# A change to a kernel

A Trainium2 kernel in Tile. Each change is traced through the code before it is run; then its result is given, and at the end why.

## The inputs

From the reference program:

~~~python
D_MODEL = 2048
BATCH = 1
SEQ = 512
DEPTH = 1
CHUNK = 64
EPS = 1e-6
MIN_FORGET = 1e-30
A_VAL = 128
A_KEY = 128
A_VW = D_MODEL // 2
A_HEADS = A_VW // A_VAL
A_KW = A_HEADS * A_KEY
B_WIDTH = D_MODEL // 2
B_WINDOWS = (2, 4, 8, 16)
B_GROUPS = len(B_WINDOWS)
B_GW = B_WIDTH // B_GROUPS
IN_SIZES = (A_KW, A_KW, A_VW, A_VW, B_WIDTH, B_WIDTH, D_MODEL, D_MODEL)
IN_COLS = sum(IN_SIZES)
IN_SPLITS = [int(v) for v in np.cumsum(IN_SIZES)[:-1]]
kernel_name = "hybrid_hgrn2_pool_gated_trunk"
_drawn_inputs = setup_inputs
def setup_inputs(seed: int = 0) -> dict:
    key = jax.random.key(seed)
    ks = jax.random.split(key, 16)
    nrm = jax.random.normal
    f32 = jnp.float32
    return {
        "x": nrm(ks[0], (BATCH, SEQ, D_MODEL), f32),
        "c": nrm(ks[1], (BATCH, D_MODEL), f32),
        "w_ada": nrm(ks[2], (DEPTH, D_MODEL, 3 * D_MODEL), f32) * (0.5 * D_MODEL ** -0.5),
        "b_ada": nrm(ks[3], (DEPTH, 3 * D_MODEL), f32) * 0.02,
        "norm_pre": 1.0 + 0.1 * nrm(ks[4], (DEPTH, D_MODEL), f32),
        "norm_post": 1.0 + 0.1 * nrm(ks[5], (DEPTH, D_MODEL), f32),
        "w_in": nrm(ks[6], (DEPTH, D_MODEL, IN_COLS), f32) * D_MODEL ** -0.5,
        "lower_bounds": nrm(ks[7], (DEPTH, A_KW), f32),
        "hgrn_norm": 1.0 + 0.1 * nrm(ks[8], (DEPTH, A_VW), f32),
        "pool_w": nrm(ks[9], (DEPTH, B_GROUPS, B_GW, B_GW), f32) * B_GW ** -0.5,
        "pool_scale": 1.0 + 0.1 * nrm(ks[10], (DEPTH, B_WIDTH), f32),
        "w_proj_a": nrm(ks[11], (DEPTH, A_VW, D_MODEL), f32) * A_VW ** -0.5,
        "w_proj_b": nrm(ks[12], (DEPTH, B_WIDTH, D_MODEL), f32) * B_WIDTH ** -0.5,
        "w_out": nrm(ks[13], (DEPTH, D_MODEL, D_MODEL), f32) * D_MODEL ** -0.5,
    }
def setup_inputs(seed=0):
    import zlib
    import numpy as np
    out = dict(_drawn_inputs(seed))
    spreads = {}
    factors = {}
    for name, (base, spread) in spreads.items():
        noise = np.random.default_rng([zlib.crc32(name.encode()), seed]).standard_normal(out[name].shape)
        drawn = base * np.exp(spread * noise) if base else spread * noise
        out[name] = __import__('jax').numpy.asarray(drawn.astype(out[name].dtype))
    for name, factor in factors.items():
        out[name] = (out[name] * factor).astype(out[name].dtype)
    return out
~~~

## The kernel

This version passes the check below. Lines that stand in the diff are not repeated here, as marked.

~~~python
# ... lines 1 to 4 stand in the diff
from concourse.masks import make_identity
from concourse._compat import with_exitstack
F32 = mybir.dt.float32
F32R = mybir.dt.float32r
I32 = mybir.dt.int32
AF = mybir.ActivationFunctionType
ALU = mybir.AluOpType
P = 128
D = 2048
S = 512
KT = D // P
TT = S // P
NH = 8
EPS = 1e-6
# ... lines 19 to 24 stand in the diff
@with_exitstack
def trunk(ctx, tc, x, c, w_ada, b_ada, norm_pre, norm_post, w_in, lower_bounds, hgrn_norm,
          pool_w, pool_scale, w_proj_a, w_proj_b, w_out, out):
    nc = tc.nc
    x, w_ada, w_in, out = x[0], w_ada[0], w_in[0], out[0]
    pool_w, w_proj_a, w_proj_b, w_out = pool_w[0], w_proj_a[0], w_proj_b[0], w_out[0]
    const = ctx.enter_context(tc.tile_pool(name="const", bufs=1))
    act = ctx.enter_context(tc.tile_pool(name="act", bufs=1))
    ring = ctx.enter_context(tc.tile_pool(name="ring", bufs=1))
    small = ctx.enter_context(tc.tile_pool(name="small", bufs=2))
    dram = ctx.enter_context(tc.tile_pool(name="dram", bufs=1, space=bass.MemoryType.DRAM))
    ps = ctx.enter_context(tc.tile_pool(name="ps", bufs=4, space=bass.MemoryType.PSUM))
    pg = ctx.enter_context(tc.tile_pool(name="pg", bufs=4, space=bass.MemoryType.PSUM))
    def t_h(name, dt=F32R):
        return act.tile([P, S], dt, tag="h", bufs=32, name=name)
    def t_s(name, dt=F32):
        return act.tile([P, S], dt, tag="s", bufs=32, name=name)
    def t_w(name, n=S, dt=F32):
        return act.tile([P, 528], dt, tag="w", bufs=10, name=name)[:, :n]
    def t_ps(name):
        return ps.tile([P, S], F32, tag="ps", name=name)
    def t_pg(name):
        return pg.tile([P, S], F32, tag="pg", name=name)
    last_load = [None]
    def load(dst, src):
        if last_load[0] is None:
            d = nc.sync.dma_start(dst, src)
        else:
            with tc.issue_after(last_load[0]):
# ... lines 54 to 61 stand in the diff
    nc.vector.memset(ones, 1.0)
    ones_v = const.tile([P, P], F32R, name="ones_v")
    nc.vector.tensor_scalar(ones_v, ones, 1.0 / P, None, op0=ALU.mult)
    eps_t = const.tile([P, 1], F32, name="eps_t")
    nc.vector.memset(eps_t, EPS)
    scan_mask = const.tile([P, S], F32, name="scan_mask")
    nc.vector.memset(scan_mask, 1.0)
    nc.vector.memset(scan_mask.rearrange("p (c t) -> p c t", t=CH)[:, :, 0:1], 0.0)
# ... lines 70 to 78 stand in the diff
                                pattern=[[-step, nb], [0, m]], channel_multiplier=1)
# ... lines 80 to 89 stand in the diff
        (R_C, R_NP, c), (R_NP, R_SH, norm_pre), (R_SH, R_LB, b_ada[:, 0:2 * D]),
        (R_LB, R_HN, lower_bounds), (R_HN, R_PS, hgrn_norm), (R_PS, NR, pool_scale),
    ):
        nc.scalar.dma_start(vec_in[r0:r1, :], src.rearrange("o (r p) -> (o r) p", p=P))
    def w_piece(name, src, k0, nk, c0, n, eng=None):
        raw = ring.tile([P, nk, n], F32, tag="raw", bufs=4, name=f"{name}_raw")
        load(raw, src[k0 * P:(k0 + nk) * P, c0:c0 + n].rearrange("(k p) n -> p k n", p=P))
# ... lines 97 to 103 stand in the diff
        last_hi[0] = ins_of(nc.scalar.copy(hi, src))
# ... lines 105 to 113 stand in the diff
    nc.vector.tensor_copy(vec, vp[:, :NR])
    c_act = const.tile([P, KT], F32, name="c_act")
    nc.scalar.activation(c_act, vec[:, R_C:R_NP], AF.Silu)
    lb_raw = vec[:, R_LB:R_HN]
    lb = const.tile([P, NH], F32, name="lb")
    oml = const.tile([P, NH], F32, name="oml")
    lb_e = const.tile([P, NH], F32, name="lb_e")
    lb_r = const.tile([P, NH], F32, name="lb_r")
    lb_m = const.tile([P, NH], F32, name="lb_m")
    nc.vector.tensor_copy(lb_m, lb_raw)
    nc.vector.tensor_sub(lb_e, lb_raw, lb_m)
    nc.scalar.activation(lb_e, lb_e, AF.Exp)
    nc.vector.reciprocal(lb_r, lb_e)
    nc.vector.tensor_mul(lb_e, lb_e, lb_r)
    nc.vector.tensor_sub(lb, lb_e, lb_e)
    nc.vector.tensor_scalar(oml, lb, -1.0, 1.0, op0=ALU.mult, op1=ALU.add)
    ada_acc = {}
    def ada_sum(k, k0, n, src):
        if k < 2:
            ada_acc[k0, k] = t_w(f"ada_acc_{k0}_{k}", n)
        acc = ada_acc[k0, k % 2]
        if k < 2:
            nc.vector.tensor_scalar(acc, src, c_act[:, k:k + 1], None, op0=ALU.mult)
        else:
            nc.vector.scalar_tensor_tensor(acc, src, c_act[:, k:k + 1], acc, op0=ALU.mult, op1=ALU.add)
        if k == KT - 1:
            nc.vector.tensor_add(acc, acc, ada_acc[k0, 0])
            ada_acc[k0] = acc
    def ada(k0, nk, rows=range(KT)):
        n = 2 * nk * P
        for k in rows:
            a = (t_h(f"ada_{k0}_{k}", F32) if k0 < 4 else t_s(f"ada_{k0}_{k}"))[:, :n]
            load(a.rearrange("p (s n) -> p s n", s=2),
                 w_ada[k * P:(k + 1) * P, 0:2 * D].rearrange("p (s n) -> p s n", s=2)[:, :, k0 * P:(k0 + nk) * P])
            ada_sum(k, k0, n, a)
    for kr in range(0, KT, 4):
        a0 = ring.tile([P, 4, 2, P], F32, tag="raw", bufs=4, name=f"ada_0_{kr}")
        for i in range(2):
            load(a0[:, :, i], w_ada[kr * P:(kr + 4) * P, i * D:i * D + P].rearrange("(r p) n -> p r n", p=P))
        for r in range(4):
            ada_sum(kr + r, 0, 2 * P, a0[:, r].rearrange("p s n -> p (s n)"))
    xq = [[t_s(f"x_{t}_{j}") for j in range(4)] for t in range(TT)]
    for t in range(TT):
        for j in range(4):
            load(xq[t][j], x[t * P:(t + 1) * P, j * S:(j + 1) * S])
    def rstd_of(ssum, n, tag, r):
        v = small.tile([P, 1], F32, tag=f"{tag}_v", name=f"{tag}_v")
        r0 = small.tile([P, 1], F32, tag=f"{tag}_r", name=f"{tag}_r")
        y = small.tile([P, 1], F32, tag=f"{tag}_y", name=f"{tag}_y")
        nc.vector.tensor_scalar(v, ssum, 1.0 / n, EPS, op0=ALU.mult, op1=ALU.add)
        nc.scalar.activation(r0, v, AF.Sqrt)
        nc.vector.reciprocal(r0, r0)
        nc.vector.scalar_tensor_tensor(y, r0, r0, v, op0=ALU.mult, op1=ALU.mult)
        nc.vector.tensor_scalar(y, y, -0.5, 1.5, op0=ALU.mult, op1=ALU.add)
        nc.vector.tensor_mul(r, r0, y)
    g_base = const.tile([P, KT], F32, name="g_base")
    nc.vector.scalar_tensor_tensor(g_base, vec[:, R_SC:R_LB], 1.0, vec[:, R_NP:R_SH], op0=ALU.add, op1=ALU.mult)
    warm = small.tile([P, 1], F32, tag="warm", name="warm")
    nc.scalar.activation(warm, lb_e[:, 0:1], AF.Sqrt)
    ssx = const.tile([P, TT, 4], F32, name="ssx")
    rx = const.tile([P, TT], F32, name="rx")
    diag = [const.tile([P, P], F32, name=f"diag_{t}") for t in range(TT)]
    with tc.high_priority():
        for t in range(TT):
            for j in range(4):
                junk = t_w(f"junk_{t}_{j}")
                nc.scalar.activation(junk, xq[t][j], AF.Square, accum_out=ssx[:, t, j:j + 1])
            s1 = small.tile([P, 1], F32, tag="s1", name=f"ssx_{t}")
            nc.vector.reduce_sum(s1, ssx[:, t], axis=mybir.AxisListType.X)
            rstd_of(s1, D, "rx", rx[:, t:t + 1])
            rx_done = nc.vector.tensor_scalar(diag[t], ident, rx[:, t:t + 1], None, op0=ALU.mult)
    hh, hl = [None] * KT, [None] * KT
    def make_h(k0, nk):
        acc = ada_acc[k0]
        mp = t_pg(f"mod_ps_{k0}")
        for i in range(2 * nk):
            nc.tensor.matmul(mp[:, i:i + 1], acc[:, i * P:(i + 1) * P], ones[:, 0:1], start=True, stop=True)
        sh = const.tile([P, nk], F32, name=f"sh_{k0}")
        g = const.tile([P, nk], F32, name=f"g_{k0}")
        for r in range(nk):
            k = k0 + r
            nc.scalar.activation(g[:, r:r + 1], mp[:, nk + r:nk + r + 1], AF.Identity,
                                 scale=vec[:, R_NP + k:R_NP + k + 1], bias=g_base[:, k:k + 1])
            nc.scalar.activation(sh[:, r:r + 1], mp[:, r:r + 1], AF.Identity, bias=vec[:, R_SH + k:R_SH + k + 1])
        for r in range(nk):
            k = k0 + r
            tp = t_pg(f"xT_{k}")
            for t in range(TT):
                o, xs = tp[:, t * P:(t + 1) * P], xq[t][k // 4][:, (k % 4) * P:(k % 4 + 1) * P]
                if k < 4:
                    nc.tensor.matmul(o, xs, diag[t], start=True, stop=True)
                else:
                    nc.tensor.transpose(o, xs, ident)
            hf = t_w(f"hf_{k}")
            nc.scalar.activation(hf, tp, AF.Identity, scale=g[:, r:r + 1], bias=sh[:, r:r + 1])
            hh[k], hl[k] = split(f"h_{k}", hf, t_h, nc.gpsimd)
    def cols(name, src, k0, nk, c0, xh, xl, outs, k_first, k_last, eng=None):
        cols_mm(w_piece(name, src, k0, nk, c0, P * len(outs), eng), k0, nk, xh, xl, outs, k_first, k_last)
    def cols_mm(w, k0, nk, xh, xl, outs, k_first, k_last):
        wh, wl = w
        for m, o in enumerate(outs):
            for r in range(nk):
                k = k0 + r
                mm3(o, wh[:, r, m * P:(m + 1) * P], wl[:, r, m * P:(m + 1) * P],
                    xh[k], xl[k], k == k_first, k == k_last)
    def proj2(name, src, nk, c0, xh, xl, outs):
        for k0 in range(0, nk, 4):
            cols(f"{name}_{k0}", src, k0, 4, c0, xh, xl, outs, 0, nk - 1)
    def in2(name, c0):
        outs = [t_ps(f"{name}_ps0"), t_ps(f"{name}_ps1")]
        proj2(name, w_in, KT, c0, hh, hl, outs)
        return outs
    a_raw, q_t, v_t = [None] * NH, [None] * NH, [[None] * TT for _ in range(2)]
    def evac_f(h, p):
        a_raw[h] = t_s(f"a_{h}")
        nc.scalar.copy(a_raw[h], p)
    def evac_q(h, p):
        q_t[h] = t_s(f"q_{h}")
        nc.scalar.activation(q_t[h], p, AF.Silu)
    def v_half(i):
        outs = [t_ps(f"v_{i}_ps{t}") for t in range(TT)]
        for k0 in range(0, KT, 2):
            wh, wl = w_piece(f"v_{i}_{k0}", w_in, k0, 2, OFF_V + i * S, S)
            for r in range(2):
# ... lines 238 to 246 stand in the diff
                nc.scalar.copy(v_t[i][t], outs[t])
            else:
                nc.vector.tensor_copy(v_t[i][t], outs[t])
    y_dram = [dram.tile([NH, P, S], F32, name="ya_dram"), dram.tile([NH, P, S], F32, name="yb_dram")]
    sz_a = [None] * NH
    o_sb = [None] * NH
    def hgrn(h):
        lb_h, oml_h = lb[:, h:h + 1], oml[:, h:h + 1]
        sg = t_w(f"sg_{h}")
        nc.scalar.activation(sg, a_raw[h], AF.Sigmoid)
        kk = t_w(f"k_{h}")
        nc.scalar.activation(kk, a_raw[h], AF.Sigmoid, scale=-1.0)
        nc.vector.tensor_scalar(kk, kk, oml_h, None, op0=ALU.mult)
        nc.vector.tensor_scalar(sg, sg, oml_h, lb_h, op0=ALU.mult, op1=ALU.add)
        nc.vector.tensor_scalar(sg, sg, MIN_FORGET, None, op0=ALU.max)
        l1 = t_w(f"l1_{h}")
        nc.vector.tensor_scalar(l1, sg, 1.0 / LN_SPLIT, None, op0=ALU.min)
        nc.vector.tensor_scalar(sg, sg, 1.0 / LN_SPLIT, None, op0=ALU.max)
        nc.scalar.activation(l1, l1, AF.Ln, scale=LN_SPLIT)
        nc.scalar.activation(sg, sg, AF.Ln)
        nc.vector.tensor_add(l1, l1, sg)
        v2 = lambda t: t.rearrange("p (b two) -> p b two", two=2)
        kp, qp = t_w(f"kp_{h}"), t_w(f"qp_{h}")
        nc.scalar.activation(v2(kp)[:, :, 0], v2(l1)[:, :, 1], AF.Exp, scale=0.5)
        nc.scalar.activation(v2(kp)[:, :, 1], v2(l1)[:, :, 1], AF.Exp, scale=-0.5)
        q = q_t[h]
        nc.vector.tensor_mul(v2(qp)[:, :, 0], v2(q)[:, :, 0], v2(kp)[:, :, 1])
        nc.vector.tensor_mul(v2(qp)[:, :, 1], v2(q)[:, :, 1], v2(kp)[:, :, 0])
        nc.vector.tensor_mul(kp, kk, kp)
        L = sg
# ... lines 277 to 323 stand in the diff
        nc.vector.tensor_sub(R.rearrange("p (c t) -> p c t", t=CH), Lc[:, :, CH - 1:CH].to_broadcast([P, 8, CH]), Lc)
        nc.scalar.activation(R, R, AF.Exp)
        G = small.tile([P, 2, 8], F32, tag="G", name=f"G_{h}")
        nc.gpsimd.memset(G, 0.0)
        T4 = T.rearrange("p (a b) -> p a b", b=4)
        G4 = G[:, 0].rearrange("p (a b) -> p a b", b=4)
        nc.gpsimd.tensor_copy(G4[:, :, 0], T4[:, :, 1])
        nc.gpsimd.tensor_copy(G4[:, :, 3], T4[:, :, 2])
        nc.gpsimd.tensor_copy(G[:, 1, 2:3], T[:, 3:4])
        nc.gpsimd.tensor_add(G[:, 1, 1:2], G[:, 1, 2:3], T[:, 2:3])
        nc.gpsimd.tensor_add(G[:, 1, 0:1], G[:, 1, 1:2], T[:, 1:2])
        nc.gpsimd.tensor_copy(G[:, 1, 5:6], T[:, 4:5])
# ... lines 336 to 390 stand in the diff
        sz_a[h] = sz
    def finish_a(h):
        y = o_sb[h]
        nc.vector.scalar_tensor_tensor(y, y, vec[:, R_HN + h:R_HN + h + 1], sz_a[h], op0=ALU.mult, op1=ALU.mult)
        nc.gpsimd.dma_start(y_dram[0][h], y)
    pooled = [None] * NH
    def pool_tile(i, p):
        w = WINDOWS[i // 2]
        v = t_w(f"vb_{i}", 528)
        nc.vector.memset(v[:, 0:16], 0.0)
        nc.scalar.copy(v[:, 16:528], p)
        cur, n, lo = v, 1, 0
        while n < w:
            nxt = t_w(f"vb_{i}_{n}", 528)
            lo += n
            nc.vector.tensor_add(nxt[:, lo:528], cur[:, lo:528], cur[:, lo - n:528 - n])
            cur, n = nxt, 2 * n
        if w > 1:
            nc.vector.scalar_tensor_tensor(cur[:, 16:16 + w - 1], cur[:, 16:16 + w - 1], float(w),
                                           inv_pos[:, 0:w - 1], op0=ALU.mult, op1=ALU.mult)
        pl = t_w(f"pl_{i}")
        nc.vector.scalar_tensor_tensor(pl, cur[:, 16:528], 1.0 / w, v[:, 16:528], op0=ALU.mult, op1=ALU.subtract)
        pooled[i] = split(f"pl_{i}", pl, t_s)
    def pool_group(gi, zp):
        hi, lo = w_piece(f"pw_{gi}", pool_w[gi], 0, 2, 0, 256)
        for m in range(2):
            i = 2 * gi + m
            sz = t_w(f"szb_{i}")
            nc.scalar.activation(sz, zp[m], AF.Silu)
            mx = t_pg(f"mix_{i}")
            for k in range(2):
                ph, pl = pooled[2 * gi + k]
                mm3(mx, hi[:, k, m * P:(m + 1) * P], lo[:, k, m * P:(m + 1) * P], ph, pl, k == 0, k == 1)
            y = t_w(f"yb_{i}")
            nc.vector.scalar_tensor_tensor(y, mx, vec[:, R_PS + i:R_PS + i + 1], sz, op0=ALU.mult, op1=ALU.mult)
            nc.gpsimd.dma_start(y_dram[1][i], y)
    gate = [None] * 4
    def gate_rows(j, k):
        if k == 0:
            gate[j] = t_w(f"gate_{j}")
        t = t_w(f"gw_{j}_{k}")
        load(t, w_ada[k * P:(k + 1) * P, 2 * D + j * S:2 * D + (j + 1) * S])
        if k == 0:
            nc.vector.tensor_scalar(gate[j], t, c_act[:, 0:1], None, op0=ALU.mult)
        else:
            nc.vector.scalar_tensor_tensor(gate[j], t, c_act[:, k:k + 1], gate[j], op0=ALU.mult, op1=ALU.add)
    def gate_finish(j):
        acc = gate[j]
        br = t_w(f"bg_{j}")
        load(br[0:1, :], b_ada[:, 2 * D + j * S:2 * D + (j + 1) * S])
        nc.vector.tensor_add(acc[0:1, :], acc[0:1, :], br[0:1, :])
# ... lines 442 to 448 stand in the diff
    gp = nc.gpsimd
    def banks(name):
        return [t_ps(f"{name}_{i}") for i in range(4)], [t_pg(f"{name}_{i}") for i in range(4, 6)]
    saved = {"A": [None] * 6, "B": [None] * 6}
    def w_part(name, k0, k1):
        return [w_piece(f"{name}_{k0}_{i}", w_in, k0, k1 + 1 - k0, c0, n * P, gp)
                for i, (c0, n) in enumerate({"A": A, "B": B}[name])]
    def mm_part(name, w, banks_, k0, k1, k_first, k_last):
        for i in range(2):
            cols_mm(w[i], k0, k1 + 1 - k0, hh, hl, banks_[i], k_first, k_last)
    def spill(name, banks_):
        for i, p in enumerate(banks_[0] + banks_[1]):
            if saved[name][i] is None:
                saved[name][i] = t_s(f"saved_{name}_{i}")
                nc.scalar.copy(saved[name][i], p)
            else:
                nc.vector.tensor_add(saved[name][i], p, saved[name][i])
    def x_scale(j):
        for t in range(TT):
            nc.scalar.activation(xq[t][j], xq[t][j], AF.Copy, scale=rx[:, t:t + 1])
    runs = [("A", (0, 0), (1, 2)), ("B", (0, 0), (1, 2), (3, 4)), ("A", (3, 4), (5, 6)), ("B", (5, 6), (7, 8)),
            ("A", (7, 8), (9, 10)), ("B", (9, 10), (11, 12)), ("A", (11, 12), (13, 14), (15, 15)), ("B", (13, 14), (15, 15))]
    chunks = [(r[0], k0, k1, r[1][0], r[-1][1]) for r in runs for k0, k1 in r[1:]]
    H0, H1 = range(KT // 2), range(KT // 2, KT)
    ada_at = {0: [(1, range(KT))], 1: [(3, H0)], 2: [(3, H1)], 3: [(5, H0)], 4: [(5, H1)], 5: [(7, H0)], 6: [(7, H1)],
              7: [(9, H0)], 8: [(9, H1)], 9: [(11, H0)], 10: [(11, H1)], 11: [(13, H0)], 12: [(13, H1)], 13: [(15, range(KT))]}
    h_at = {0: 0, 1: 1, 3: 3, 5: 5, 7: 7, 9: 9, 11: 11, 13: 13, 14: 15}
    scale_at = {2: 1, 5: 2, 9: 3}
    w_next = w_part("A", 0, 0)
    for n, (name, k0, k1, k_first, k_last) in enumerate(chunks):
        w, w_ins = w_next, last_w[0]
        for k, rows in ada_at.get(n, ()):
            with tc.issue_after(ins_of(rx_done)):
                ada(k, 1 if k == 15 else 2, rows)
        if n + 1 < len(chunks):
            w_next = w_part(*chunks[n + 1][:3])
        if n in h_at:
            with tc.issue_after(w_ins) if n > 1 else nullcontext():
                make_h(h_at[n], 1 if h_at[n] in (0, 15) else 2)
        if n in scale_at:
            with tc.issue_after(last_hi[0]):
                x_scale(scale_at[n])
        if k0 == k_first:
            p = banks(f"g0_{n}")
        mm_part(name, w, p, k0, k1, k_first, k_last)
        if k1 == k_last:
            spill(name, p)
    for i in range(4):
        a_raw[i], a_raw[4 + i] = saved["A"][i], saved["B"][i]
    for i in range(2):
# ... lines 499 to 524 stand in the diff
                i = (b * KT + m) * 2 + n
                gate_rows(i // KT, i % KT)
            if (m + 2) % 8 == 0:
                gate_finish((b * KT + m) // 8)
            for r in range(2):
                sig[b][m + r] = t_s(f"sig{b}_{m + r}")
                nc.scalar.activation(sig[b][m + r], o2[r], AF.Sigmoid)
    yh, yl = [[None] * NH, [None] * NH], [[None] * NH, [None] * NH]
    for b in range(2):
        for k in range(NH):
            y = t_w(f"y{b}_{k}")
            nc.gpsimd.dma_start(y, y_dram[b][k])
            yh[b][k], yl[b][k] = split(f"y{b}_{k}", y, t_h)
    mh, ml = [None] * KT, [None] * KT
    for m in range(0, KT, 2):
        pa = [t_ps(f"pa_{m}"), t_ps(f"pa_{m + 1}")]
        proj2(f"pa{m}", w_proj_a, NH, m * P, yh[0], yl[0], pa)
        pb = [t_pg(f"pb_{m}"), t_pg(f"pb_{m + 1}")]
        proj2(f"pb{m}", w_proj_b, NH, m * P, yh[1], yl[1], pb)
        for r in range(2):
            sa, sb = sig[0][m + r], sig[1][m + r]
            nc.vector.tensor_mul(sa, pa[r], sa)
            nc.vector.tensor_mul(sb, pb[r], sb)
            mg = t_w(f"mg_{m + r}")
            nc.vector.tensor_add(mg, sa, sb)
            mh[m + r], ml[m + r] = split(f"m_{m + r}", mg, t_s)
    og = [[None] * 4 for _ in range(TT)]
    xr = [[None] * 4 for _ in range(TT)]
    ss = [const.tile([P, 4], F32, name=f"ss_{t}") for t in range(TT)]
    def out_cols(j, split_k, done):
        alloc = t_ps if j % 2 == 0 else t_pg
# ... lines 556 to 564 stand in the diff
            for t in range(TT):
                for r in range(2):
                    mm(t, k + r, r, w)
        rest = [(k, piece(k)) for k in range(split_k, KT, 2)]
        for t in range(TT):
            for k, w in rest:
                for r in range(2):
                    mm(t, k + r, r, w)
            junk = t_w(f"ojunk_{j}_{t}")
            nc.scalar.activation(junk, outs[t], AF.Square, accum_out=ss[t][:, j:j + 1])
            og[t][j] = t_h(f"og_{t}_{j}", F32)
            nc.vector.tensor_mul(og[t][j], outs[t], gate[j])
            done(t)
    def finish(t):
        s1 = small.tile([P, 1], F32, tag="s1", name=f"s1_{t}")
        nc.vector.reduce_sum(s1, ss[t], axis=mybir.AxisListType.X)
        ro = small.tile([P, 1], F32, tag="ro", name=f"ro_{t}")
        rstd_of(s1, D, "ro", ro)
        for j in range(4):
            if j == 0:
                nc.gpsimd.tensor_scalar(og[t][j], og[t][j], ro, 1.0, op0=ALU.mult, op1=ALU.mult)
                nc.gpsimd.tensor_add(og[t][j], og[t][j], xr[t][j])
            else:
                nc.vector.scalar_tensor_tensor(og[t][j], og[t][j], ro, xr[t][j], op0=ALU.mult, op1=ALU.add)
            nc.sync.dma_start(out[t * P:(t + 1) * P, j * S:(j + 1) * S], og[t][j])
    for j in range(3):
        out_cols(j, KT, lambda t: None)
    for t in range(TT):
        for j in range(4):
            xr[t][j] = t_h(f"xr_{t}_{j}", F32)
            nc.gpsimd.dma_start(xr[t][j], x[t * P:(t + 1) * P, j * S:(j + 1) * S])
    out_cols(3, KT // 2, finish)
_INS = ["x", "c", "w_ada", "b_ada", "norm_pre", "norm_post", "w_in", "lower_bounds", "hgrn_norm",
        "pool_w", "pool_scale", "w_proj_a", "w_proj_b", "w_out"]
_OUTS = [((1, 512, 2048), "float32")]
def kernel(**inputs):
    import numpy as _np
    import concourse.bacc as _bacc
    import concourse.tile as _tile
    from concourse import mybir as _mybir
    from concourse.bass_utils import run_bass_kernel_spmd as _run
    nc = _bacc.Bacc("TRN2", target_bir_lowering=False, num_devices=1)
    arrays, args = {}, []
    for name in _INS:
        a = _np.ascontiguousarray(inputs[name])
        arrays[f"in_{name}_dram"] = a
        args.append(nc.dram_tensor(f"in_{name}_dram", a.shape, _mybir.dt.from_np(a.dtype), kind="ExternalInput").ap())
    for i, (shape, dtype) in enumerate(_OUTS):
        dt = _mybir.dt.from_np(_np.dtype(dtype))
        args.append(nc.dram_tensor(f"out_{i}_dram", shape, dt, kind="ExternalOutput").ap())
    with _tile.TileContext(nc) as tc:
        trunk(tc, *args)
    r = _run(nc, [arrays], core_ids=[0])
    got = tuple(r.results[0][f"out_{i}_dram"] for i in range(len(_OUTS)))
    return got[0]
~~~

## The check

Each version is built for the chip and then run in the instruction-level simulator with its race detector on. The run must end, and the outputs must be finite and agree with the reference within bounds. A version can fail by a data race, a semaphore race, a deadlock, NaN or inf, wrong values, a read of memory that it has not written, or a refusal by the build. The simulator fills memory that was never written with NaN and refuses most reads of bytes that still belong to an earlier tile. Tile gives a tile its slot at its first write; tiles of one tag take their slots in the order in which the code first writes them, while other ready work may be reordered; a deadlock over slots is found when the kernel is built.

## Change 1, to the kernel above

~~~diff
--- before.py
+++ after.py
@@ -1,4 +1,5 @@
 from contextlib import ExitStack, nullcontext
+from itertools import cycle
 import concourse.bass as bass
 import concourse.tile as tile
 from concourse import mybir
@@ -19,6 +20,7 @@
 MIN_FORGET = 1e-30
 CH = 64
 LN_SPLIT = 2.0**50
+D0, D1, D2, D3, D4, D5, D6 = 12, 10, 10, 10, 6, 5, 6
 WINDOWS = (2, 4, 8, 16)
 OFF_Q, OFF_F, OFF_V, OFF_ZA = 0, 1024, 2048, 3072
 OFF_VB, OFF_ZB, OFF_GA, OFF_GB = 4096, 5120, 6144, 8192
@@ -54,8 +56,33 @@
                 d = nc.sync.dma_start(dst, src)
         last_load[0] = ins_of(d)
     last_hi, last_w = [None], [None]
+    turn = cycle((0, 1))
     def ins_of(d):
         return getattr(d, "ins", d)
+    in_order, last_mm = [False], [None]
+    def matmul(o, lhsT, rhs, start, stop):
+        if in_order[0] and last_mm[0] is not None:
+            with tc.issue_after(last_mm[0]):
+                d = nc.tensor.matmul(o, lhsT, rhs, start=start, stop=stop)
+        else:
+            d = nc.tensor.matmul(o, lhsT, rhs, start=start, stop=stop)
+        last_mm[0] = ins_of(d)
+    def transpose(o, src):
+        with tc.issue_after(last_mm[0]):
+            last_mm[0] = ins_of(nc.tensor.transpose(o, src, ident))
+    steps, wait, heads_done = [], [0], []
+    def tick(n=1):
+        wait[0] -= n
+        while steps and wait[0] <= 0:
+            try:
+                wait[0] += next(steps[0])
+            except StopIteration:
+                steps.pop(0)
+        if not steps:
+            wait[0] = 0
+    def finish_heads(n):
+        while steps and len(heads_done) < n:
+            tick(1)
     ident = const.tile([P, P], F32, name="ident")
     make_identity(nc, ident)
     ones = const.tile([P, P], F32, name="ones")
@@ -70,9 +97,8 @@
     inv_pos = const.tile([P, 16], F32, name="inv_pos")
     for i in range(16):
         nc.gpsimd.memset(inv_pos[:, i:i + 1], 1.0 / (i + 1))
-    def band_mask(name, step, lo, hi, m):
-        nb = CH // m
-        t = const.tile([P, CH], F32, name=name)
+    def band_mask(name, step, lo, hi, m, nb):
+        t = const.tile([P, nb * m], F32, name=name)
         nc.gpsimd.memset(t, 1.0)
         v = t.rearrange("p (b r) -> p b r", r=m)
         nc.gpsimd.affine_select(out=v, in_=v, compare_op=ALU.is_ge, fill=0.0, base=-lo,
@@ -80,10 +106,11 @@
         nc.gpsimd.affine_select(out=v, in_=v, compare_op=ALU.is_ge, fill=0.0, base=hi,
                                 pattern=[[step, nb], [0, m]], channel_multiplier=-1)
         return t
-    masks = {m: band_mask(f"mask_{m}", 2 * m, 0, m - 1, m) for m in (2, 4, 8, 16)}
+    masks = {m: [band_mask(f"mask_{m}_{i}", 4 * m, i * m, i * m + m - 1, (3 - i) * m, P // (4 * m)) for i in range(3)]
+             for m in (2, 8)}
     mask_pair = const.tile([P, P], F32, name="mask_pair")
     for i in range(2):
-        nc.gpsimd.tensor_copy(mask_pair.rearrange("p (b two) -> p b two", two=2)[:, :, i], band_mask(f"mask_pair_{i}", 2, 0, i, 1))
+        nc.gpsimd.tensor_copy(mask_pair.rearrange("p (b two) -> p b two", two=2)[:, :, i], band_mask(f"mask_pair_{i}", 2, 0, i, 1, CH))
     vec_in = const.tile([96, P], F32, name="vec_in")
     R_C, R_NP, R_SH, R_SC, R_LB, R_HN, R_PS, NR = 0, 16, 32, 48, 64, 72, 80, 88
     for r0, r1, src in (
@@ -97,7 +124,7 @@
         hi = ring.tile([P, nk, n], F32R, tag="whi", bufs=4, name=f"{name}_hi")
         lo = ring.tile([P, nk, n], F32R, tag="wlo", bufs=4, name=f"{name}_lo")
         last_w[0] = ins_of(nc.scalar.copy(hi, raw))
-        (eng or nc.vector).tensor_sub(lo, raw, hi.bitcast(F32))
+        (eng or (nc.gpsimd if steps and next(turn) else nc.vector)).tensor_sub(lo, raw, hi.bitcast(F32))
         return hi, lo
     def split(name, src, alloc, eng=None):
         hi, lo = alloc(f"{name}_hi", F32R), alloc(f"{name}_lo", F32R)
@@ -105,9 +132,11 @@
         (eng or nc.vector).tensor_sub(lo, src, hi.bitcast(F32))
         return hi, lo
     def mm3(o, wh, wl, xh, xl, first, last):
-        nc.tensor.matmul(o, wh, xh, start=first, stop=False)
-        nc.tensor.matmul(o, wh, xl, start=False, stop=False)
-        nc.tensor.matmul(o, wl, xh, start=False, stop=last)
+        matmul(o, wh, xh, first, False)
+        matmul(o, wh, xl, False, False)
+        matmul(o, wl, xh, False, last)
+        if in_order[0]:
+            tick()
     vp = t_pg("vec_ps")
     nc.tensor.transpose(vp[:, :NR], vec_in[:NR, :], ident[:NR, :NR])
     vec = const.tile([P, NR], F32, name="vec")
@@ -238,9 +267,10 @@
                 k = k0 + r
                 for t in range(TT):
                     sl = slice(t * P, (t + 1) * P)
-                    nc.tensor.matmul(outs[t], hh[k][:, sl], wh[:, r], start=k == 0, stop=False)
-                    nc.tensor.matmul(outs[t], hh[k][:, sl], wl[:, r], start=False, stop=False)
-                    nc.tensor.matmul(outs[t], hl[k][:, sl], wh[:, r], start=False, stop=k == KT - 1)
+                    matmul(outs[t], hh[k][:, sl], wh[:, r], k == 0, False)
+                    matmul(outs[t], hh[k][:, sl], wl[:, r], False, False)
+                    matmul(outs[t], hl[k][:, sl], wh[:, r], False, k == KT - 1)
+                    tick()
         for t in range(TT):
             v_t[i][t] = t_s(f"v_{i}_{t}")
             if t % 2:
@@ -277,47 +307,63 @@
         nc.vector.tensor_tensor_scan(L, scan_mask, l1, 0.0, op0=ALU.mult, op1=ALU.add)
         sd = t_w(f"sd_{h}")
         nc.gpsimd.memset(sd, 0.0)
-        def level_mm(o, ktile, qsel):
-            for cc in range(TT):
-                nc.tensor.matmul(o[:, cc], ktile[:, cc * P:(cc + 1) * P], qsel(cc), start=True, stop=True)
+        sc = sd.rearrange("p (c t) -> p c t", c=TT)
+        def quarter_operands(m):
+            nb = P // (4 * m)
+            E = t_w(f"E_{h}_{m}")
+            Er, Lr = (t.rearrange("p (b r) -> p b r", r=m) for t in (E, L))
+            nc.vector.tensor_sub(Er, Lr[:, :, m - 1:m].to_broadcast([P, S // m, m]), Lr)
+            nc.scalar.activation(E, E, AF.Exp)
+            nc.vector.tensor_mul(E, kk, E)
+            qs = []
+            for half in range(2):
+                qt = t_w(f"qs_{h}_{m}_{half}", 384)
+                sl = slice(half * 256, half * 256 + 256)
+                Lv, qv = (t[:, sl].rearrange("p (c b n) -> p c b n", c=2, n=4 * m) for t in (L, q))
+                dst = [qt.rearrange("p (c t) -> p c t", c=2)[:, :, c0:c0 + w * 32].rearrange("p c (b n) -> p c b n", n=w * m)
+                       for c0, w in ((0, 3), (96, 2), (160, 1))]
+                for i in range(3):
+                    nc.vector.tensor_sub(dst[i], Lv[:, :, :, (i + 1) * m:],
+                                         Lv[:, :, :, (i + 1) * m - 1:(i + 1) * m].to_broadcast([P, 2, nb, (3 - i) * m]))
+                nc.scalar.activation(qt, qt, AF.Exp)
+                for i in range(3):
+                    nc.vector.tensor_mul(dst[i], qv[:, :, :, (i + 1) * m:], dst[i])
+                qs.append(qt)
+            return E, qs
+        def quarter_scores(m, E, qs):
+            nb = P // (4 * m)
+            for half in range(2):
+                o = t_pg(f"lv_{h}_{m}_{half}")[:, :384].rearrange("p (c t) -> p c t", c=2)
+                for c in range(2):
+                    cc = 2 * half + c
+                    matmul(o[:, c], E[:, cc * P:(cc + 1) * P], qs[half][:, c * 192:(c + 1) * 192], True, True)
+                sv = sc[:, 2 * half:2 * half + 2].rearrange("p c (b n) -> p c b n", n=4 * m)
+                for i, (c0, w) in enumerate(((0, 3), (96, 2), (160, 1))):
+                    nc.vector.copy_predicated(
+                        sv[:, :, :, (i + 1) * m:],
+                        masks[m][i].rearrange("p (b n) -> p b n", n=w * m).bitcast(I32).unsqueeze(1).to_broadcast([P, 2, nb, w * m]),
+                        o[:, :, c0:c0 + w * 32].rearrange("p c (b n) -> p c b n", n=w * m))
+        E2 = quarter_operands(2)
+        yield D0
         po = t_pg(f"po_{h}")
-        level_mm(po.rearrange("p (c t) -> p c t", c=TT), kp, lambda cc: qp[:, cc * P:(cc + 1) * P])
-        nc.vector.copy_predicated(sd.rearrange("p (c t) -> p c t", c=TT),
-                                  mask_pair.bitcast(I32).unsqueeze(1).to_broadcast([P, TT, P]),
+        for cc in range(TT):
+            sl = slice(cc * P, (cc + 1) * P)
+            matmul(po[:, sl], kp[:, sl], qp[:, sl], True, True)
+        nc.vector.copy_predicated(sc, mask_pair.bitcast(I32).unsqueeze(1).to_broadcast([P, TT, P]),
                                   po.rearrange("p (c t) -> p c t", c=TT))
-        pair = None
-        for li, m in enumerate((2, 4, 8, 16, 32)):
-            nb = S // (2 * m)
-            Lv = L.rearrange("p (b two r) -> p b two r", two=2, r=m)
-            ref = Lv[:, :, 0, m - 1:m].to_broadcast([P, nb, m])
-            E = t_w(f"E_{h}_{m}")
-            Ev = E.rearrange("p (b two r) -> p b two r", two=2, r=m)
-            nc.vector.tensor_sub(Ev[:, :, 0, :], ref, Lv[:, :, 0, :])
-            nc.vector.tensor_sub(Ev[:, :, 1, :], Lv[:, :, 1, :], ref)
-            nc.scalar.activation(E, E, AF.Exp)
-            qs = t_w(f"qs_{h}_{m}")
-            qv = q.rearrange("p (b two r) -> p b two r", two=2, r=m)
-            nc.vector.tensor_mul(qs[:, :S // 2].rearrange("p (b r) -> p b r", r=m), qv[:, :, 1, :], Ev[:, :, 1, :])
-            if li % 2 == 0:
-                pair = t_pg(f"lv_{h}_{m}").rearrange("p (e c t) -> p e c t", e=2, c=TT)
-            o = pair[:, li % 2]
-            if m < 32:
-                nc.vector.tensor_mul(E, kk, E)
-                level_mm(o, E, lambda cc: qs[:, cc * CH:(cc + 1) * CH])
-                nc.vector.copy_predicated(
-                    sd.rearrange("p (c b two r) -> p c b two r", c=TT, two=2, r=m)[:, :, :, 1, :],
-                    masks[m].rearrange("p (b r) -> p b r", r=m).bitcast(I32).unsqueeze(1).to_broadcast([P, TT, CH // m, m]),
-                    o.rearrange("p c (b r) -> p c b r", r=m))
-            else:
-                ks = t_w(f"ks_{h}", S // 2)
-                nc.vector.tensor_mul(ks.rearrange("p (b r) -> p b r", r=m),
-                                     kk.rearrange("p (b two r) -> p b two r", two=2, r=m)[:, :, 0, :], Ev[:, :, 0, :])
-                for cc in range(TT):
-                    sl = slice(cc * CH, (cc + 1) * CH)
-                    nc.tensor.matmul(o[:CH, cc], ks[:, sl], qs[:, sl], start=True, stop=True)
-                sv = sd.rearrange("p (c b two r) -> p c b two r", c=TT, two=2, r=m)
-                for b in range(2):
-                    nc.vector.tensor_copy(sv[b * CH:b * CH + m, :, b, 1, :], o[b * m:(b + 1) * m, :, b * m:(b + 1) * m])
+        E8 = quarter_operands(8)
+        yield D1
+        quarter_scores(2, *E2)
+        m = 32
+        Lv, qv, kv = (t.rearrange("p (b two r) -> p b two r", two=2, r=m) for t in (L, q, kk))
+        ref = Lv[:, :, 0, m - 1:m].to_broadcast([P, 8, m])
+        E = t_w(f"E_{h}_{m}")
+        Ev = E.rearrange("p (two b r) -> p two b r", two=2, r=m)
+        nc.vector.tensor_sub(Ev[:, 0], ref, Lv[:, :, 0, :])
+        nc.vector.tensor_sub(Ev[:, 1], Lv[:, :, 1, :], ref)
+        nc.scalar.activation(E, E, AF.Exp)
+        nc.vector.tensor_mul(Ev[:, 0], kv[:, :, 0, :], Ev[:, 0])
+        nc.vector.tensor_mul(Ev[:, 1], qv[:, :, 1, :], Ev[:, 1])
         Lc = L.rearrange("p (c t) -> p c t", t=CH)
         T = Lc[:, :, CH - 1]
         R = t_w(f"R_{h}")
@@ -336,55 +382,70 @@
         nc.gpsimd.tensor_add(G[:, 1, 6:7], G[:, 1, 5:6], T[:, 5:6])
         nc.gpsimd.tensor_add(G[:, 1, 7:8], G[:, 1, 6:7], T[:, 6:7])
         nc.scalar.activation(G, G, AF.Exp)
-        A = L
+        A = t_w(f"A_{h}")
         nc.scalar.activation(A, L, AF.Exp)
         nc.vector.tensor_mul(A, q, A)
         nc.vector.tensor_mul(R, kk, R)
-        o = pair[:, 1]
-        for cc in range(TT):
-            nc.tensor.matmul(o[:CH, cc], R[:, cc * P:cc * P + CH], A[:, cc * P + CH:(cc + 1) * P], start=True, stop=True)
-        nc.vector.tensor_copy(sd.rearrange("p (c t) -> p c t", c=TT)[:CH, :, CH:], o[:CH])
-        X = t_w(f"X_{h}")
+        yield D2
+        quarter_scores(8, *E8)
         def scaled(dst, src, c0, g):
             nc.vector.tensor_mul(dst.rearrange("p (c t) -> p c t", t=CH),
                                  src[:, c0 * CH:c0 * CH + dst.shape[1]].rearrange("p (c t) -> p c t", t=CH),
                                  G[:, g, c0:c0 + dst.shape[1] // CH].unsqueeze(2).to_broadcast([P, dst.shape[1] // CH, CH]))
+        X, Y = t_w(f"X_{h}"), t_w(f"Y_{h}")
+        scaled(Y[:, 0:256], R, 0, 1)
+        scaled(Y[:, 256:512], A, 4, 1)
         scaled(X[:, 0:128], R, 0, 0)
         scaled(X[:, 128:256], A, 2, 0)
         scaled(X[:, 256:384], R, 4, 0)
         scaled(X[:, 384:512], A, 6, 0)
-        Y = t_w(f"Y_{h}")
-        scaled(Y[:, 0:256], R, 0, 1)
-        scaled(Y[:, 256:512], A, 4, 1)
-        so = [t_w(f"so0_{h}", 384), t_w(f"so1_{h}", 384)]
-        far = [t_pg(f"far0_{h}"), t_pg(f"far1_{h}")]
-        nc.tensor.matmul(far[0][:, 0:128], X[:, 0:128], X[:, 128:256], start=True, stop=True)
-        nc.tensor.matmul(far[0][:, 128:384], Y[:, 0:128], Y[:, 256:512], start=True, stop=True)
-        nc.tensor.matmul(far[1][:, 0:256], Y[:, 128:256], Y[:, 256:512], start=True, stop=True)
-        nc.tensor.matmul(far[1][:, 256:384], X[:, 256:384], X[:, 384:512], start=True, stop=True)
-        nc.scalar.copy(so[0], far[0][:, :384])
-        nc.vector.tensor_copy(so[1], far[1][:, :384])
+        yield D3
+        pair = t_pg(f"lv_{h}_32").rearrange("p (e c t) -> p e c t", e=2, c=TT)
+        for cc in range(TT):
+            sl = slice(cc * CH, (cc + 1) * CH)
+            matmul(pair[:CH, 0, cc], E[:, sl], E[:, 256 + cc * CH:256 + (cc + 1) * CH], True, True)
+            matmul(pair[:CH, 1, cc], R[:, cc * P:cc * P + CH], A[:, cc * P + CH:(cc + 1) * P], True, True)
+        sv = sd.rearrange("p (c b two r) -> p c b two r", c=TT, two=2, r=m)
+        for b in range(2):
+            nc.vector.tensor_copy(sv[b * CH:b * CH + m, :, b, 1, :], pair[b * m:(b + 1) * m, 0, :, b * m:(b + 1) * m])
+        nc.vector.tensor_copy(sc[:CH, :, CH:], pair[:CH, 1])
+        far = t_pg(f"far_{h}")
+        matmul(far[:, 0:128], X[:, 0:128], X[:, 128:256], True, True)
+        matmul(far[:, 128:256], X[:, 256:384], X[:, 384:512], True, True)
+        for i in range(2):
+            transpose(far[:, 256 + i * P:256 + (i + 1) * P], Y[:, i * P:(i + 1) * P])
+        so = t_w(f"so_{h}")
+        nc.scalar.copy(so, far)
+        yield D4
+        V = [v_t[h // 4][t][:, (h % 4) * P:(h % 4 + 1) * P] for t in range(TT)]
+        sp = t_pg(f"state_{h}")[:, :P]
+        for i in range(2):
+            matmul(sp, so[:, 256 + i * P:256 + (i + 1) * P], V[i], i == 0, i == 1)
+        st = t_w(f"state_{h}_sb", P)
+        nc.scalar.copy(st, sp)
+        yield D5
         op = t_pg(f"o_{h}")
-        V = [v_t[h // 4][t][:, (h % 4) * P:(h % 4 + 1) * P] for t in range(TT)]
-        nc.tensor.matmul(op[:, 0:128], V[0], sd[:, 0:128], start=True, stop=False)
-        nc.tensor.matmul(op[:, 128:512], V[0], so[0], start=False, stop=False)
-        nc.tensor.matmul(op[:, 128:256], V[1], sd[:, 128:256], start=False, stop=False)
-        nc.tensor.matmul(op[:, 256:512], V[1], so[1][:, 0:256], start=False, stop=False)
-        nc.tensor.matmul(op[:, 256:384], V[2], sd[:, 256:384], start=False, stop=False)
-        nc.tensor.matmul(op[:, 384:512], V[2], so[1][:, 256:384], start=False, stop=False)
-        nc.tensor.matmul(op[:, 384:512], V[3], sd[:, 384:512], start=False, stop=True)
+        matmul(op[:, 0:128], V[0], sd[:, 0:128], True, False)
+        matmul(op[:, 128:256], V[0], so[:, 0:128], False, False)
+        matmul(op[:, 128:256], V[1], sd[:, 128:256], False, False)
+        matmul(op[:, 256:384], V[2], sd[:, 256:384], False, False)
+        matmul(op[:, 384:512], V[2], so[:, 128:256], False, False)
+        matmul(op[:, 384:512], V[3], sd[:, 384:512], False, False)
+        matmul(op[:, 256:512], st, Y[:, 256:512], False, True)
         o = t_s(f"o_{h}")
         nc.scalar.copy(o, op)
         sq = t_w(f"sq_{h}")
         nc.scalar.activation(sq, op, AF.Square)
         sqh, sql = split(f"sq_{h}", sq, lambda name, dt: t_w(name, S, dt))
+        yield D6
         ms = t_pg(f"ms_{h}")
-        nc.tensor.matmul(ms, ones_v, sqh, start=True, stop=False)
-        nc.tensor.matmul(ms, ones_v, sql, start=False, stop=True)
+        matmul(ms, ones_v, sqh, True, False)
+        matmul(ms, ones_v, sql, False, True)
         nc.scalar.activation(sq, ms, AF.Sqrt, bias=eps_t)
         nc.vector.reciprocal(sq, sq)
         nc.vector.tensor_mul(o, o, sq)
         o_sb[h] = o
+        heads_done.append(h)
     def gate_a(h, p):
         sz = t_w(f"sza_{h}")
         nc.scalar.activation(sz, p, AF.Silu)
@@ -442,7 +503,7 @@
         np_b = t_w(f"npost_{j}")
         load(np_b, norm_post[:, j * S:(j + 1) * S].to_broadcast([P, S]))
         gp = t_pg(f"gate_ps_{j}")
-        nc.tensor.matmul(gp, ones, acc, start=True, stop=True)
+        matmul(gp, ones, acc, True, True)
         nc.vector.tensor_mul(acc, gp, np_b)
     A = [(OFF_F, 4), (OFF_Q, 2)]
     B = [(OFF_F + S, 4), (OFF_Q + 256, 2)]
@@ -499,26 +560,28 @@
         for n, q in ((i, saved["A"][4 + i]), (2 + i, saved["B"][4 + i])):
             q_t[n] = q
             nc.scalar.activation(q, q, AF.Silu)
+    in_order[0] = True
     v_half(0)
-    hgrn(0)
-    for n, h in enumerate((4, 6)):
+    steps += [hgrn(h) for h in range(4)]
+    for h in (4, 6):
         o2 = in2(f"q{h}", OFF_Q + h * P)
         evac_q(h, o2[0]); evac_q(h + 1, o2[1])
-        hgrn(1 + n)
     v_half(1)
-    hgrn(3)
+    steps += [hgrn(h) for h in range(4, NH)]
     for gi in range(4):
         o2 = in2(f"vb{gi}", OFF_VB + gi * 256)
         pool_tile(2 * gi, o2[0]); pool_tile(2 * gi + 1, o2[1])
         o2 = in2(f"zb{gi}", OFF_ZB + gi * 256)
         pool_group(gi, o2)
-        hgrn(4 + gi)
-    for h in range(0, NH, 2):
-        o2 = in2(f"za{h}", OFF_ZA + h * P)
-        gate_a(h, o2[0]); gate_a(h + 1, o2[1])
-        finish_a(h); finish_a(h + 1)
     sig = [[None] * KT, [None] * KT]
     for b, off in ((0, OFF_GA), (1, OFF_GB)):
+        if b == 1:
+            finish_heads(NH)
+            for h in range(0, NH, 2):
+                o2 = in2(f"za{h}", OFF_ZA + h * P)
+                for i in range(2):
+                    gate_a(h + i, o2[i])
+                    finish_a(h + i)
         for m in range(0, KT, 2):
             o2 = in2(f"g{b}_{m}", off + m * P)
             for n in range(4):
@@ -556,9 +619,9 @@
         outs = [alloc(f"out_{j}_{t}") for t in range(TT)]
         def mm(t, k, r, w):
             sl = slice(t * P, (t + 1) * P)
-            nc.tensor.matmul(outs[t], mh[k][:, sl], w[0][:, r], start=k == 0, stop=False)
-            nc.tensor.matmul(outs[t], mh[k][:, sl], w[1][:, r], start=False, stop=False)
-            nc.tensor.matmul(outs[t], ml[k][:, sl], w[0][:, r], start=False, stop=k == KT - 1)
+            matmul(outs[t], mh[k][:, sl], w[0][:, r], k == 0, False)
+            matmul(outs[t], mh[k][:, sl], w[1][:, r], False, False)
+            matmul(outs[t], ml[k][:, sl], w[0][:, r], False, k == KT - 1)
         piece = lambda k: w_piece(f"wo_{j}_{k}", w_out, k, 2, j * S, S)
         for k in range(0, split_k, 2):
             w = piece(k)
~~~

### Trace

1. Hunks in diff order:
- `cycle` is imported, and constants `D0..D6 = 12, 10, 10, 10, 6, 5, 6` are added.
- New helpers are `matmul`/`transpose`, which chain PE instructions by `issue_after(last_mm[0])`, and `steps`, `tick`, `finish_heads`.
- `band_mask` takes `nb`. Masks for m=2 and 8 come in three shapes of 96, 64 and 32 columns.
- `w_piece` may put `lo` on gpsimd. `mm3` ticks once, and `v_half` ticks once per (k, t).
- `hgrn` becomes a generator with seven yields and new quarter-level tiles in tags `w` and `pg`. A second-level state `st` replaces part of `far`.
- The driver queues heads 0-3 after `v_half(0)` and heads 4-7 after `v_half(1)`. The `za` work moves between the two gate halves.
- `out_cols` and `gate_finish` use `matmul`.

2. Masks. For m=2, nb=16, and widths 3m, 2m and m give 96, 64 and 32 columns. For m=8, nb=4 gives the same widths. The destination offsets 0, 96 and 160 total 192 per chunk, and two chunks make 384 columns, inside one 512-column bank. Row p of block b is kept when 0 <= p - 4m·b - i·m <= m-1, which is quarter i against the later quarters. The bounds `-lo` and `hi` express exactly that, so shapes and meaning agree.

3. Are the new operands legal? `lo` on gpsimd reads `raw` and `hi`, both in SBUF. The added PSUM reads are on Vector or Scalar, and `copy_predicated` has only `o` in PSUM. `far` is one 512-column bank of fp32 results. No engine reaches a memory it cannot.

4. Does the `op` group clear its own sums? `V[0] x sd` has start=True, clearing the bank's bits. Later matmuls use start=False: a clear column is overwritten, a set one is added to. Columns 128:256, 256:384 and 384:512 first overwrite, and then `st x Y[:, 256:512]` adds. The `first_mm` rule on the Trainium skill's PSUM page fits this. Algebraically, `state` sums K·V over tokens 0..255 (transposed Y blocks against V[0] and V[1]), and `Y[:,256:512]` applies it to the second half. The values close.

5. Tick count. `in2` has 4 pieces x 2 outputs x 4 k = 32 ticks. `v_half` has 16 x 4 = 64. `pool_group` has 2 x 2 = 4. During `v_half(0)` `steps` is empty, so `wait` stays 0. From the first queueing:
- q4 ends at 32, q6 at 64, `v_half(1)` at 128.
- Each pool group adds 32+32+4 = 68, so the pool loop ends at 400.
- `in2("g0_0")` ends at 432.

6. Segment times. For head 0, tick 1 runs the first segment and leaves `wait` at 11. The next ones run at 12, 22, 32, 42, 48, 53 and 59. At 59 `StopIteration` pops the head and the loop starts the next one in the same tick with wait 12. Head h therefore starts at 59h: head 1 at 59, head 2 at 118, head 7 at 413. Head 7's segment after `yield D0` runs at 425, and the one after `yield D1` at 435. The four heads are not exhausted when heads 4-7 are appended, so no gap shifts this.

7. Tag `w` (10 slots) inside a head. At `yield D0` the live tiles are L (`sg`), `kk`, `kp`, `qp`, `sd`, `E_2` and two `qs_2`, which is 8. After `po`, `kp` and `qp` are dead, and `quarter_operands(8)` adds three. At `yield D1` the live tiles are L, `kk`, `sd`, `E_2`, `qs_2_0`, `qs_2_1`, `E_8`, `qs_8_0` and `qs_8_1`: 9. The next segment frees three before `E_32`, `R` and `A`, so it again peaks at 9. A head alone fits.

8. Can pool work inserted at such a yield block? At tick 192 head 3 (start 177, second segment 189, third 199) holds 9. `szb_0` takes slot 10 and `yb_0` waits. PE still goes on: `mix_1` and the next `vb` pieces need no new `w` tile, and their weight loads have no `w` load before them. Two `ps` banks are free, and two of four `pg` banks remain for head 3's `lv` tiles. `quarter_scores(2)` at 199 frees three slots. This place closes.

9. What about `gate_rows` after `in2("g0_0")`, at tick 432? Head 7 stands between 425 and 435, holding 9 tiles. The first call has k=0:
- `load(t, ...)` writes `gw_0_0` and takes slot 10.
- `tensor_scalar(gate[j], t, ...)` is the first write of `gate_0`. It needs an eleventh slot, and `gw_0_0` is released only after this very instruction.
- `gw_0_1`, `gw_0_2` and `gw_0_3` follow in the same tag and cannot be first written earlier.

10. Could PE run ahead and free head 7's tiles, as in step 8? The next weights come from `in2("g0_2")`, whose `load` is under `issue_after(last_load[0])`. That chain passes through `load(gw_0_3)` and `load(gw_0_1)`, both waiting for a `w` slot, so the raw pieces for ticks 433-435 are never loaded. Their matmuls cannot run. `quarter_scores(2, *E2)` is traced at tick 435, and its `matmul` calls are under `issue_after(last_mm[0])`, so they sit behind those matmuls. They are the last readers of `E_2` and `qs_2`. The remaining tiles (L, `kk`, `sd`, `E_8`, `qs_8`) have readers in that segment or later ones. The cycle is: `gate_0` slot -> `quarter_scores(2)` -> matmul of `g0_2` -> its load -> `gw_0_1` load -> `gate_0` slot.

11. Is another release possible? `l1`, `kp` and `qp` of head 7 were already counted dead. `szb`/`yb` of group 3 are also finished. The nine are a floor, so reordering does not help.

12. Remaining places. Tag `s` just after tick 128 holds 21 head tiles plus up to 8 pooled, under 32. After head 7 it would hold 16 `sig` and 8 `o`, then 32 `sig`. `finish_heads(NH)` finds no work left, since head 7 would end at 472, before the `b == 1` part. Names `o_sb`, `q_t` and `v_t` are filled before their generators reach them.

13. Weighing. Arithmetic, masks and accumulation hold. The `w` ring meets a closed cycle at tick 432, on every schedule, because both the load chain and the PE chain are fixed edges. The forecast is a slot deadlock found while the kernel is built.

Verdict before the run: it deadlocks (chance of passing: 6 in 100).

### Result

The version deadlocked.

~~~text
DeadlockException: Deadlock detected!
Tile gate_0_5272 (needed by I-5275, InstTensorScalarPtr from kernel.py::495) is waiting for a slot of tag 'w' of pool 'act' (bufs=10); all of that tag's slots are held by E_7_2_5157, E_7_8_5231, gw_0_0_5273, k_7_5136, qs_7_2_0_5161, qs_7_2_1_5169, qs_7_8_0_5235, qs_7_8_1_5243, sd_7_5155, sg_7_5134.
If the tiles on a line above must be live at the same time, raise bufs= for their tag or give some of them another tag.
  line 678, in kernel: with _tile.TileContext(nc) as tc:
~~~

## Trying a fix

Steps 9 and 10 found it: `gate_0`, needed by I-5275, lacks a slot because head 7's nine tiles and `gw_0_0` fill tag `w`'s 10. A repair must keep staged rows out of that ring; tag `s` has room, whereas four lasting gates would overfill it.

~~~diff
--- before.py
+++ after.py
@@ -490,5 +490,5 @@
         if k == 0:
             gate[j] = t_w(f"gate_{j}")
-        t = t_w(f"gw_{j}_{k}")
+        t = t_s(f"gw_{j}_{k}")
         load(t, w_ada[k * P:(k + 1) * P, 2 * D + j * S:2 * D + (j + 1) * S])
         if k == 0:
~~~

`gate_0` takes the tenth `w` slot and head 7 continues within nine, since `quarter_scores(2)` frees three before `E_32`, `R` and `A`. The row loads no longer hold up the next weights. Tag `s` is the new risk: late in `b == 1` it holds 30 `sig` tiles, leaving two slots through which the last four rows must cycle. Their readers need no later matmul. A hidden fault after tick 432 remains possible. Chance of passing: 83 in 100.

The patched version passed the check.

The patched version passed in the simulator, not on a chip: moving `gw` to tag `s` cures the deadlock and keeps all of the change. It gives up some spare room in `s`. One claim is too strong: "A repair must keep staged rows out of that ring". Starting the rows after head 7 ends, at tick 472, would also avoid its nine tiles.

## Why change 1 failed

A slot wait is safe only if some holder's last access can run without the waiter. Here two `issue_after` edges in the code, on loads and on matmuls, put the readers behind it; the message reports slots, not these chains. Before the change `hgrn` ran whole before any `gate_rows` was traced, and matmuls had no such chain.

On a chip. The build stops while the instructions are being ordered, so no program exists and nothing reaches a chip.

The trace in hindsight. The forecast of the trace was right, and steps 9 and 10 decided it. Step 12 is wrong on one name: `o_sb` is not filled before its generator reaches it, since the generator itself fills it at its end and `finish_a` reads it; `q_t` and `v_t` are as stated. Step 8 tested only pool group 0. `pool_tile` at ticks 296 and 364 also falls where a head holds eight tiles and it wants three; the patched version leaves those places as they were and builds, so they clear. It also keeps the arithmetic of steps 2 and 4 and agrees with the reference.

To carry over. When a generator is suspended between traced matmuls and the matmuls and loads are each chained in trace order, count the ring slots it holds at each yield against the tiles of the same tag that the inserted code needs at once. If the sum exceeds `bufs`, follow both chains to see whether the releasing reader waits behind the blocked tile.
